# A change to a kernel

A Trainium2 kernel in raw Bass. Each change is traced through the code before it is run; then its result is given, and at the end why.

## The inputs

From the reference program:

~~~python
D_MODEL = 1024
BATCH = 1
SEQ = 512
DEPTH = 2
GRID_W = 64
CTX_LEN = 256
HEAD_DIM = 64
N_MIXERS = 4
GROUP_HEADS = D_MODEL // (N_MIXERS * HEAD_DIM)
GROUP_WIDTH = GROUP_HEADS * HEAD_DIM
KV_HEADS = GROUP_HEADS // 2
KV_WIDTH = KV_HEADS * HEAD_DIM
Q_BLOCK = 128
WINDOW = 128
ROPE_THETA = 10000.0
GLA_DK = HEAD_DIM // 2
GLA_KW = GROUP_HEADS * GLA_DK
GLA_GATE_RANK = 16
GLA_GATE_TAU = 16.0
GLA_CHUNK = 64
MLSTM_CHUNK = 64
D_FF = 4 * D_MODEL
N_MOD = 6
EPS = 1e-6
NEG = -1e30
IN_SPLITS = (GROUP_WIDTH, KV_WIDTH, KV_WIDTH,
             GROUP_WIDTH, KV_WIDTH, KV_WIDTH,
             GLA_KW, GLA_KW, GROUP_WIDTH, GROUP_WIDTH, 2 * GLA_GATE_RANK,
             GROUP_WIDTH, GROUP_WIDTH, GROUP_WIDTH, GROUP_WIDTH,
             2 * GROUP_HEADS, 2 * GROUP_HEADS)
IN_WIDTH = sum(IN_SPLITS)
kernel_name = 'hybrid_parallel_heads_dit_block'
_drawn_inputs = setup_inputs
def setup_inputs(seed: int = 0) -> dict:
    key = jax.random.key(seed)
    ks = jax.random.split(key, 24)
    f32 = jnp.float32
    nrm = lambda k, shape, s: jax.random.normal(k, shape, f32) * s
    D = D_MODEL
    return {
        'x': nrm(ks[0], (BATCH, SEQ, D), 1.0),
        'c': nrm(ks[1], (BATCH, D), 1.0),
        'ctx': nrm(ks[2], (BATCH, CTX_LEN, D), 1.0),
        'c_ctx': nrm(ks[3], (D,), 1.0),
        'w_mod': nrm(ks[4], (DEPTH, D, N_MOD * D), 0.5 * D ** -0.5),
        'b_mod': nrm(ks[5], (DEPTH, N_MOD * D), 0.02),
        'g_norm1': 1.0 + nrm(ks[6], (DEPTH, D), 0.02),
        'g_norm2': 1.0 + nrm(ks[7], (DEPTH, D), 0.02),
        'w_in': nrm(ks[8], (DEPTH, D, IN_WIDTH), D ** -0.5),
        'g_q_a': 1.0 + nrm(ks[9], (DEPTH, HEAD_DIM), 0.02),
        'g_k_a': 1.0 + nrm(ks[10], (DEPTH, HEAD_DIM), 0.02),
        'g_q_b': 1.0 + nrm(ks[11], (DEPTH, HEAD_DIM), 0.02),
        'g_k_b': 1.0 + nrm(ks[12], (DEPTH, HEAD_DIM), 0.02),
        'sink_b': nrm(ks[13], (DEPTH, GROUP_HEADS), 0.5),
        'w_gla_gate': nrm(ks[14], (DEPTH, 2, GLA_GATE_RANK, GLA_KW), GLA_GATE_RANK ** -0.5),
        'b_gla_gate': nrm(ks[15], (DEPTH, 2, GLA_KW), 0.1),
        'g_gla_out': 1.0 + nrm(ks[16], (DEPTH, HEAD_DIM), 0.02),
        'b_mlstm_i': nrm(ks[17], (DEPTH, 2, GROUP_HEADS), 0.1),
        'b_mlstm_f': 3.0 + nrm(ks[18], (DEPTH, 2, GROUP_HEADS), 0.5),
        'g_mlstm_out': 1.0 + nrm(ks[19], (DEPTH, HEAD_DIM), 0.02),
        'w_out': nrm(ks[20], (DEPTH, D, D), D ** -0.5),
        'w_mlp1': nrm(ks[21], (DEPTH, D, D_FF), D ** -0.5),
        'w_mlp2': nrm(ks[22], (DEPTH, D_FF, D), D_FF ** -0.5),
    }
def setup_inputs(seed=0):
    import zlib
    import numpy as np
    out = dict(_drawn_inputs(seed))
    spreads = {}
    factors = {'g_norm1': 6.718,
     'g_norm2': 4.381,
     'g_q_a': 8.0,
     'g_k_a': 8.0,
     'g_q_b': 8.0,
     'g_k_b': 8.0,
     'sink_b': 8.0,
     'b_gla_gate': 8.0,
     'g_gla_out': 8.0,
     'b_mlstm_i': 64.0,
     'g_mlstm_out': 64.0}
    for name, (base, spread) in spreads.items():
        noise = np.random.default_rng([zlib.crc32(name.encode()), seed]).standard_normal(out[name].shape)
        drawn = base * np.exp(spread * noise) if base else spread * noise
        out[name] = __import__('jax').numpy.asarray(drawn.astype(out[name].dtype))
    for name, factor in factors.items():
        out[name] = (out[name] * factor).astype(out[name].dtype)
    return out
~~~

## The kernel

This version passes the check below. Parts that the changes do not touch are left out, as marked.

~~~python
import numpy as np
import concourse.bass as bass
from concourse import mybir
F32 = mybir.dt.float32
F32R = mybir.dt.float32r
BF16 = mybir.dt.bfloat16
U8 = mybir.dt.uint8
ALU = mybir.AluOpType
ACT = mybir.ActivationFunctionType
AX_X = mybir.AxisListType.X
P = 128
D_MODEL = 1024
# ... lines 13 to 18 left out
KD = D_MODEL // P
TILES = T // P
LAT_TILES = SEQ // P
# ... lines 22 to 28 left out
WC = 256
MOD_SLOTS = N_MOD * D_MODEL // WC
IN_SLOTS = 12
OUT_SLOTS = D_MODEL // WC
QUARTERS = 4
BLOCKS = 4
PROJ = IN_SLOTS + OUT_SLOTS
LAYER_SLOTS = PROJ + QUARTERS * 2 * BLOCKS
PHASES = 14
FIRST_MODS = 8
# ... lines 39 to 41 left out
IN_MODS = len(MOD_AT)
OUT_MODS = (8, 0)
Q_MODS = 2
# ... lines 45 to 63 left out
C_IDENT, C_BLOCK, C_SWAP = 0, P, 2 * P
# ... lines 65 to 83 left out
class Tally:
    def __init__(self):
        self.n = 0
        self.term = None
    def add(self, k=1):
        self.n += k
        return self.at(0)
    def at(self, back):
        v = self.n + back
        return v if self.term is None else self.term + v
    def enter(self, i, per):
        self.start, self.per = self.n, per
        if i is not None:
            self.term = i * per
    def leave(self, times):
        assert self.n - self.start == self.per, (self.n, self.start, self.per)
        self.n = self.start + self.per * times
        self.term = None
def build(nc, x_in, ctx_in, w_big, w_mod, vecs, consts, gla_gate, rows, out):
    def place(name, off, shape, dt=F32):
        return nc.alloc_sbuf_tensor_at(name, [P] + list(shape), dt, offset=off)
    base = (nc.sbuf_base + 63) // 64 * 64
    cur = [base]
    def keep(name, shape, dt=F32):
        size = int(np.prod(shape)) * {F32: 4, F32R: 4, BF16: 2, U8: 1}[dt]
        off = cur[0]
# ... lines 110 to 152 left out
    block = cst[:, C_BLOCK:C_BLOCK + P]
# ... lines 154 to 159 left out
    TB = T * 4
    RH = cur[0]
    RS = RH + KD * TB
    RU = RS + KD * TB
    RV = RU + 16 * TB
# ... lines 165 to 173 left out
    first_mod = [place(f"first_mod{j}", a, [KD, WC]) for j, a in enumerate(first_at)]
# ... lines 175 to 197 left out
    HALF = T // 2
    OPB = 4 * HALF * 4
    op_at = (RU + KD * TB, RU + KD * TB + 2 * OPB, RV + OPB)
    op_hi = [place(f"op_hi{r}", a, [4, HALF], F32R) for r, a in enumerate(op_at)]
    op_lo = [place(f"op_lo{r}", a + OPB, [4, HALF], F32R) for r, a in enumerate(op_at)]
    op_t = [place(f"op_t{r}", a + OPB, [4, HALF]) for r, a in enumerate(op_at)]
    t2b = place("t2b", RV, [4, HALF])
    mod_part2 = place("mod_part2", RV + 3 * OPB, [WC])
    sqt = [hid[:, 2 * i:2 * i + 2, HALF:T] for i in range(2)]
    sqa = [hid[:, 2 * i:2 * i + 2, 0:HALF] for i in range(2)]
    raw_m = place("raw_m", RS, [KD, WC])
# ... lines 209 to 250 left out
    ps = nc.alloc_psum_tensor("ps", [P, 4096], F32)
    x_keep = nc.dram_tensor("x_keep", (P, KD * T), F32).ap()
# ... lines 253 to 258 stand in the diff
        return ps[:, 2048:4096].rearrange("p (h c) -> p h c", h=4)[:, :, 0:nt * P]
    def pair(g, a=0, n=1024):
        return bank(2 * (g % 2), a, n)
    S = {}
    def sem(name):
        if name not in S:
            S[name] = nc.alloc_semaphore(name)
        return S[name]
# ... lines 267 to 276 left out
    MLP_MODS = FIRST_MODS + IN_MODS + OUT_MODS[0]
    MODS_1 = MLP_MODS + QUARTERS * Q_MODS
# ... lines 279 to 282 left out
    def chunk(t, c_):
        return wide(t)[:, :, 256 * c_:256 * c_ + 256]
# ... lines 285 to 291 stand in the diff
        h = n_q(l) // 2
        return [(0, th * h, (th + 1) * h)]
# ... lines 294 to 325 left out
    def slot_done(w):
        l = min(w // PROJ, 1)
        s_ = w - PROJ * l
        return l * (2 * PROJ - 1 + 2 * PHASES * QUARTERS) + 2 * (s_ + 1) - (1 if s_ >= 1 else 0)
# ... lines 330 to 350 left out
        at = level_half(bb[d], l, li, d)[:, :, h - 1 if d == 0 else 0]
        return bc(at, h)
    blk = nc.Block()
    with blk:
        @blk.sync
        def _(sp):
# ... lines 357 to 359 left out
            for j in range(TILES):
                src = x_in[cols(j), :] if j < LAT_TILES else ctx_in[cols(j - LAT_TILES), :]
                sp.dma_start(xin[j][:], src).then_inc(sem(f"tile_landed{j}"), 16)
            mods = Tally()
            los, sums, wts = Tally(), Tally(), Tally()
            def load_mod(idx, to=raw[1]):
                if mods.term is not None or mods.n > 0:
                    sp.wait_ge(sem("mod_summed"), mods.at(0))
                sp.dma_start(to[:], idx).then_inc(sem("mod_landed"), 16)
                mods.add()
            def load_w(idx, w):
                if w == PROJ:
                    sp.wait_ge(sem("mw_lo"), 2 * PHASES * (QUARTERS - 1) + 24)
# ... lines 373 to 380 left out
            def load_row(i):
# ... lines 382 to 384 left out
                sp.dma_start(row_w, w_mod[MODS_1 + i // 2][:, at:at + D_MODEL]).then_inc(sem("row_landed"), 16)
            def load_block(name, i, part):
                b = ("11", "12", "21", "22").index(name)
                n = PROJ + part * BLOCKS + b
# ... lines 389 to 402 stand in the diff
            load_w(wslot(1), 1)
            sp.wait_ge(sem("cs_ready"), 1)
            sp.dma_start(cs_row.rearrange("o (k p) -> p (o k)", p=P), cs[:, :, 0],
                         allow_slow_non_contiguous=True).then_inc(sem("row_landed"), 16)
            load_mod(mslot(FIRST_MODS + 1))
            for l in range(DEPTH):
# ... lines 409 to 443 left out
                sp.wait_ge(sem("big_done"), slot_done(w0 + IN_SLOTS))
                load_block("21", 0, 0)
                load_block("22", 0, 0)
                load_mod(mslot(out_mod(l, 2)))
                load_mod(mslot(out_mod(l, 3)))
                sp.wait_ge(sem("lo_ready"), PROJ)
                load_block("11", 0, 0)
                for k in range(4, OUT_MODS[0]):
                    load_mod(mslot(out_mod(l, k)))
# ... lines 453 to 491 stand in the diff
                sp.dma_start(row_c, cs_row.to_broadcast([P, D_MODEL])).then_inc(sem("row_landed"), 16)
                load_row(0)
                load_w(wslot(LAYER_SLOTS + 1), PROJ + 1)
                sp.wait_ge(sem("x_done"), 8 + 14 * QUARTERS)
# ... lines 496 to 501 left out
        def _(gp):
            def low(n, r, raw_r=0):
                gp.wait_ge(sem("hi_ready"), n)
                nc.gpsimd.tensor_tensor(w_lo[r][:], raw[raw_r][:], w_hi[r][:].bitcast(F32),
                                        ALU.subtract).then_inc(sem("lo_ready"), 1)
# ... lines 507 to 570 left out
        def _(act):
            big = Tally()
# ... lines 573 to 582 left out
                    act.wait_ge(sem("big_done"), i * 16 + slot_done(w - 2))
# ... lines 584 to 586 left out
                        act.wait_ge(sem("big_done"), slot_done(PROJ - 1) + 2 * PHASES * QUARTERS - 2 * (PROJ + 1 - w))
                    elif w >= 2:
                        act.wait_ge(sem("big_done"), slot_done(w - 2))
# ... lines 590 to 595 left out
            own = Tally()
# ... lines 597 to 640 left out
                        ins.then_inc(sem("op_hi"), 1)
# ... lines 642 to 685 left out
            def gla_step(l, q):
# ... lines 687 to 701 left out
                def widest(hf):
# ... lines 703 to 705 left out
                    for a in range(2):
                        r = slice(64 * a, 64 * a + 64)
                        t0 = 64 - 64 * a
                        dst = sacc[r, :, j0 * P:(j0 + nt) * P].rearrange("p h (t c) -> p h t c", c=P)
                        src = heads_of(nt)[r].rearrange("p h (t c) -> p h t c", c=P)
# ... lines 711 to 803 left out
                            act.wait_ge(sem("big_done"), big.at(0))
# ... lines 805 to 814 left out
            def attention(l):
# ... lines 816 to 819 left out
                act.wait_ge(sem("big_done"), big.at(0))
                def probs(u, hb):
                    m, j, p = pairs[u]
                    lo, _, _ = key_span(m, j)
# ... lines 824 to 828 left out
                def evac(u):
                    m, j, _ = pairs[u]
# ... lines 831 to 902 left out
            def plain_quarter(n_t, w0, i, last):
# ... lines 904 to 907 left out
                for s in range(QW1 + QW2):
                    for m in range(2):
                        g = 2 * s + m
                        big.add()
                        if s < QW1:
                            act.wait_ge(sem("big_done"), big.at(0))
# ... lines 914 to 923 left out
            landed_n, sums, tsum, hev, xd = Tally(), Tally(), Tally(), Tally(), Tally()
            landed_n.n = 16
            def high_w(P_, c_):
                p, r, part = P_ % 7, P_ % 2, P_ // 7
                if p in (0, 1, 6):
                    name = {0: "11", 1: "12", 6: "22"}[p]
                    act.wait_ge(tile_landed(name), landed_n.at(16 * (part + 1)))
                    src = chunk(mlp_raw[name], c_)
                else:
                    act.wait_ge(sem("mw_sum"), sums.at(8 * part + {2: (3, 4), 3: (5, 7), 4: (1, 2), 5: (6, 8)}[p][c_]))
                    src = chunk(w_sum[r], c_) if p in (2, 3) else chunk(mlp_raw[{4: "11", 5: "12"}[p]], c_)
                act.wait_ge(sem("big_done"), big.at(2 * (P_ - 2) + c_ + 1))
                nc.scalar.activation(chunk(w_hi[r], c_), src, ACT.Copy).then_inc(sem("mw_hi"), 1)
            def mlp_quarter(l, n_t, first, last, norm_next=False):
# ... lines 938 to 950 stand in the diff
                            act.wait_ge(sem("hid_sq"), T_("hsq").at({0: 2, 1: 8, 5: 4}[p]))
# ... lines 952 to 959 stand in the diff
                    if P_ in (0, 2, 3):
                        act.wait_ge(sem("big_done"), big.at(2 * P_ + c_ + 1))
                        nc.scalar.activation(at, banks_of(P_, c_, h), ACT.Copy).then_inc(sem("kept"), 1)
                    elif P_ in (1, 4, 5, 6):
                        if P_ == 6:
                            act.wait_ge(sem("big_done"), big.at(2 * P_ + c_ + 1))
                        else:
                            act.wait_ge(sem("hid_ev"), hev.at(2 * PAST_SUMS.index(P_) + c_ + 1))
# ... lines 968 to 970 left out
                def square_x(P_, c_):
                    nh, th = LAST_OF_X[P_]
                    act.wait_ge(sem("x_done"), xd.at(2 * (P_ - 7) + c_ + 1))
# ... lines 974 to 980 stand in the diff
                                         ACT.Square).then_inc(sem("sq_ready"), 1)
                    sq[th] += 1
                for P_ in range(PHASES):
                    if P_ + 1 < PHASES or not last:
                        high_w(P_ + 1, 1)
                    past_sums(P_ - 1, 1)
                    done = 8 if P_ == 10 else P_ - 1
# ... lines 988 to 996 stand in the diff
                    past_sums(P_, 0)
                if norm_next:
                    split_hi(PROJ)
                    square_x(13, 0)
                    nc.scalar.activation(tbl[:, 0:1], eps[:], ACT.Ln)
                    rstd(slice(HALF, T), bank(5, 0, HALF))
# ... lines 1003 to 1006 left out
            for l in range(DEPTH):
# ... lines 1008 to 1021 left out
                for s in range(OUT_SLOTS):
# ... lines 1023 to 1025 left out
                    elif s == 2 and l == 0:
                        act.wait_ge(sem("big_done"), slot_done(w0 + IN_SLOTS + 2))
# ... lines 1028 to 1032 left out
                if l == DEPTH - 1:
                    norm(l, 2, n_t, x_total, split=MLP_1 + 1)
                    with act.Fori(0, QUARTERS - 1) as i:
                        big.enter(i, 16)
                        T_("sq2").enter(i, 8)
                        plain_quarter(n_t, MLP_1, i, False)
                    big.leave(QUARTERS - 1)
                    T_("sq2").leave(QUARTERS - 1)
                    plain_quarter(n_t, MLP_1 + 8 * (QUARTERS - 1), None, True)
# ... lines 1042 to 1048 stand in the diff
                        if t is not own:
# ... lines 1050 to 1055 stand in the diff
                    mlp_quarter(l, n_t, False, False)
                    counted()
                for t, per in looped:
                    t.leave(QUARTERS - 2)
                mlp_quarter(l, n_t, False, True, True)
                counted()
                x_total += 14 * QUARTERS
        @blk.vector
        def _(dve):
# ... lines 1065 to 1067 left out
            big = Tally()
            own = Tally()
            def step(ins):
                ins.then_inc(sem("dve_step"), 1)
                dve.wait_ge(sem("dve_step"), own.add())
# ... lines 1073 to 1192 left out
            def tokens(l, s, m):
                g = group_of(s, m)
                dve.wait_ge(sem("big_done"), big.at(0))
                j0, n = token_tiles(l, s, m)
                src = pair(g, 0, n * 256).rearrange("p (j c) -> p j c", j=n)
# ... lines 1198 to 1202 left out
                elif s == VD_SLOT:
                    dst = vd1[:, j0:j0 + n, :, 0:64]
                    src = pair(g, 0, n * 256).rearrange("p (j h c) -> p j h c", j=n, h=4)
# ... lines 1206 to 1208 left out
            def gla_step(l, q):
# ... lines 1210 to 1224 left out
                elif q == 13:
# ... lines 1226 to 1228 left out
                    for d in range(2):
                        v.tensor_copy(dex[:, d, :], ends[d])
                        last = v.tensor_tensor(ex[:, d, :].rearrange("p (j t) -> p j t", t=P), bc(ends[d], P),
# ... lines 1232 to 1343 left out
            def mlstm_gates(l, part):
# ... lines 1345 to 1368 left out
                elif part in (2, 3):
                    if part == 2:
                        step(v.tensor_tensor(r1[R, :], gates[R, :], gates[F, :], ALU.subtract))
                    for s in range(TILES // 2 * (part - 2), TILES // 2 * (part - 1)):
# ... lines 1373 to 1380 left out
                        if s < TILES - 1:
                            for d in range(2):
# ... lines 1383 to 1386 left out
                                last = v.tensor_tensor(mp[r, jn:jn + 1], gates[f, e:e + 1], gates[r, e:e + 1], ALU.add)
# ... lines 1388 to 1420 left out
            def attention(l):
# ... lines 1422 to 1425 left out
                def maxima(u, hb):
                    m, j, p = pairs[u]
                    lo, _, _ = key_span(m, j)
# ... lines 1429 to 1451 left out
                def sums(jj):
                    m, _, _ = pairs[2 * jj]
# ... lines 1454 to 1459 left out
                def tile_out(jj):
                    m, j, _ = pairs[2 * jj]
# ... lines 1462 to 1487 left out
            def mlstm(l):
# ... lines 1489 to 1494 left out
                for s in range(TILES):
# ... lines 1496 to 1512 left out
                    for d in range(2):
                        j = ORDER[d][s]
                        if s < TILES - 1:
                            dve.wait_ge(sem("ud_done"), T_("ud").add())
                            for p_ in range(2):
                                last = v.scalar_tensor_tensor(
# ... lines 1519 to 1562 left out
                dve.wait_ge(sem("big_done"), big.add())
# ... lines 1564 to 1591 left out
            sums, los, his, ophi, tsum, hsq, kept, xd, land = [Tally() for _ in range(9)]
            land.n = 16
            def norm_mlp(l, n_t):
# ... lines 1595 to 1603 left out
                for k in range(KD):
# ... lines 1605 to 1608 left out
                    if 2 <= k < 6:
                        dve.wait_ge(sem("op_hi"), ophi.n + k - 1)
                        v.tensor_tensor(op_lo[0][:, k - 2, 0:h], h_mlp[:, k - 2, 0:h],
                                        op_hi[0][:, k - 2, 0:h].bitcast(F32), ALU.subtract).then_inc(sem("op_lo"), 1)
                dve.wait_ge(sem("rstd_ready"), T_("rstd").add())
# ... lines 1614 to 1620 stand in the diff
                dve.wait_ge(tile_landed("21"), land.at(16 * (n + 1)))
# ... lines 1622 to 1634 stand in the diff
                    else:
# ... lines 1636 to 1649 stand in the diff
                p, r = P_ % 7, P_ % 2
                dve.wait_ge(sem("mw_hi"), his.at(2 * P_ + c_ + 1))
                src = chunk(w_sum[r], c_) if p in (2, 3) else chunk(
# ... lines 1653 to 1662 stand in the diff
                elif p == 3:
                    src = t2b[:, :, 0:h]
# ... lines 1665 to 1671 stand in the diff
                def evict(P_, c_):
                    if P_ < 7 and P_ not in PAST_SUMS:
                        return
                    dve.wait_ge(sem("big_done"), big.at(2 * P_ + c_ + 1))
                    if P_ < 7:
                        nh, th, n = {1: (0, 0, 0), 4: (1, 1, 2), 5: (0, 1, 4)}[P_]
                        dst = hid[:, 4 * nh + 2 * c_:4 * nh + 2 * c_ + 2, th * h:(th + 1) * h]
                        dve.wait_ge(sem("kept"), kept.at(n + c_ + 1))
                        v.tensor_tensor(dst, banks_of(P_, c_, h), dst, ALU.add).then_inc(sem("hid_ev"), 1)
                    else:
                        nh, th = {7: (0, 0), 8: (0, 0), 9: (1, 1), 10: (0, 1), 11: (1, 1), 12: (0, 1), 13: (1, 0)}[P_]
                        dve.wait_ge(sem("x_done"), xd.at(2 * (P_ - 7) + c_ - 1))
# ... lines 1684 to 1691 left out
                def s1(part, c_):
                    dve.wait_ge(tile_landed("22"), land.at(16 * (part + 1)))
                    dve.wait_ge(sem("big_done"), big.at(PHASES * part + c_ + 1))
                    v.tensor_tensor(chunk(w_sum[part], c_), chunk(raw21, c_), chunk(raw22, c_),
                                    ALU.add).then_inc(sem("mw_sum"), 1)
                def s2_s4(part, c_):
                    dve.wait_ge(sem("big_done"), big.at(PHASES * part + 2 + c_ + 1))
                    dve.wait_ge(sem("mw_sum"), sums.at(8 * part + 2))
                    s2 = chunk(w_sum[1 - part], c_)
                    v.tensor_tensor(s2, chunk(raw22, c_), chunk(raw[0], c_), ALU.subtract).then_inc(sem("mw_sum"), 1)
                    dve.wait_ge(sem("mw_sum"), sums.at(8 * part + (5, 7)[c_]))
                    dve.wait_ge(sem("mw_lo"), los.at(PHASES * part + 2 + c_ + 1))
                    at = chunk(raw[1], c_)
                    v.tensor_tensor(at, at, s2, ALU.subtract).then_inc(sem("mw_sum"), 1)
# ... lines 1706 to 1718 left out
                for P_ in range(PHASES):
                    part, p = P_ // 7, P_ % 7
                    after = P_ + 1 if P_ + 1 < PHASES or not last else None
# ... lines 1722 to 1724 left out
                        mod_result(0)
                    if p == 1:
# ... lines 1727 to 1745 stand in the diff
                        low_w(after, 1)
                    if P_ == 6 or P_ == 13 and not last:
# ... lines 1748 to 1751 left out
                    if norm_next and P_ == 13:
                        add_sq(4, 1, 1)
# ... lines 1754 to 1761 stand in the diff
                        s1(part, 0)
                    elif p == 1:
# ... lines 1764 to 1771 left out
            for l in range(DEPTH):
# ... lines 1773 to 1799 left out
                if l == DEPTH - 1:
                    norm(l, 2, n_t)
                    looped = [(big, 16), (T_("relu"), 8), (T_("hh2"), 8), (T_("xd"), 8)]
                    with dve.Fori(0, QUARTERS - 1) as i:
                        for t, per in looped:
                            t.enter(i, per)
                        plain_quarter(l, n_t)
                    for t, per in looped:
                        t.leave(QUARTERS - 1)
# ... lines 1809 to 1817 stand in the diff
                    for t, per in plain:
# ... lines 1819 to 1824 stand in the diff
                    mlp_quarter(l, n_t, i, False, False)
                    counted()
                for t, per in looped:
                    t.leave(QUARTERS - 2)
                mlp_quarter(l, n_t, QUARTERS - 1, False, True, norm_next=True)
                counted()
                T_("xd").n = xd.n
# ... lines 1832 to 1837 left out
        def _(pe):
# ... lines 1839 to 1857 left out
            mods, copies, wts = Tally(), Tally(), Tally()
            def mod_rows_of(at, w):
                for k in range(KD):
                    g = k % 4
                    ins = mm(ps[32 * g:32 * g + 32, at:at + WC], csw[:, k, :], w[:, k, :],
                             start=(k < 4), stop=(k >= KD - 4))
# ... lines 1864 to 1870 stand in the diff
                for m in range(2 * FIRST_MODS):
                    ins = mm(bank(6, 2 * m, 2), mod_rows[:, m * P:(m + 1) * P], row2, start=True, stop=True)
                ins.then_inc(sem("mod_cols"), 1)
            def mod_rows_sum(at=7 * 512 + 256, src=raw[1]):
                pe.wait_ge(sem("mod_landed"), mods.at(1) * 16)
                mod_rows_of(at, src).then_inc(sem("mod_summed"), 1)
            def mod_columns(to=bank(6, 0, 4)):
                mods.add()
# ... lines 1879 to 1896 left out
                            ins.then_inc(sem("big_done"), 1)
# ... lines 1898 to 1907 left out
                        ins.then_inc(sem("big_done"), 1)
# ... lines 1909 to 2066 left out
                            ins.then_inc(sem("big_done"), 1)
# ... lines 2068 to 2071 left out
            def attention(l):
# ... lines 2073 to 2078 left out
                def scores(u):
# ... lines 2080 to 2082 left out
                    ra, rb = slice(0, 64), slice(64, 128)
# ... lines 2084 to 2104 left out
                def transposes(u):
                    m, j, p = pairs[u]
                    lo, keys, _ = key_span(m, j)
# ... lines 2108 to 2123 left out
                def values(u):
                    m, j, p = pairs[u]
                    _, keys, _ = key_span(m, j)
# ... lines 2127 to 2249 left out
                                    ins.then_inc(sem("big_done"), 1)
# ... lines 2251 to 2263 left out
            def plain_quarter(n_t):
                for s in range(QW1 + QW2):
                    r = s % 2
                    pe.wait_ge(sem("lo_ready"), wts.add())
                    for m in range(2):
                        g = 2 * s + m
                        if g < 2:
                            if g == 0:
                                pe.wait_ge(sem("x_done"), T_("xd").at(0))
                        elif g < 10:
                            pe.wait_ge(sem("relu_done"), T_("relu").at(g - 9 if s >= QW1 else -1))
                        else:
                            pe.wait_ge(sem("x_done"), T_("xd").at(-1))
# ... lines 2277 to 2282 left out
                        else:
                            if g == 2 * QW1:
                                feature_group(g, r, m, (hid_hi, hid_lo), n_t, (sem("hid_ready"), T_("hid").at(0)))
                                T_("hid").add(8)
                            else:
# ... lines 2288 to 2296 stand in the diff
                def term(g, k):
                    for q, (w, hl) in enumerate(w3):
                        ins = mm(bank(base + g, 0, h), wide(w)[:, k, g * P:(g + 1) * P], ops[hl][:, k, 0:h],
                                 start=(p in FRESH and k == 0 and q == 0), stop=(k == 3 and q == 2),
                                 skip_group_check=True)
                    return ins
                for c_ in range(2):
                    pe.wait_ge(sem("mw_lo"), wlo.at(2 * P_ + c_ + 1))
                    if P_ in (1, 8) and c_ == 1:
                        pe.wait_ge(sem("mod_out"), mods_out.at(1))
                    if P_ in (0, 1):
                        pe.wait_ge(sem("x_done"), xd.at((-1, -3)[P_] + c_))
                    elif P_ in (2, 6, 8):
                        pe.wait_ge(sem("hid_ev"), hev.at({2: 0, 6: 2, 8: 4}[P_] + c_ + 1))
                    elif P_ == 4:
                        pe.wait_ge(sem("kept"), kept.at(4 + c_ + 1))
                    elif P_ == 7:
# ... lines 2314 to 2326 stand in the diff
                    ins.then_inc(sem("big_done"), 1)
# ... lines 2328 to 2336 stand in the diff
                    elif P_ == 7:
                        mod_columns()
                mod_columns()
            def half_sum(th):
                pe.wait_ge(sem("acc_added"), T_("acc").add(4 if th == 1 else 2))
                all_ones = ones[:, 0:1].to_broadcast([P, P])
                for a in range(2):
                    ins = mm(bank(4 + th, 0, HALF), all_ones, sqa[th][:, a, :], start=(a == 0), stop=(a == 1))
                ins.then_inc(sem("ms_ready"), 1)
            for l in range(DEPTH):
# ... lines 2347 to 2368 left out
                if l == DEPTH - 1:
                    T_("h").add(KD)
                    looped = [(wts, 8), (T_("relu"), 8), (T_("hid"), 8), (T_("xd"), 8)]
                    with pe.Fori(0, QUARTERS - 1) as i:
                        for t, per in looped:
                            t.enter(i, per)
                        plain_quarter(n_t)
                    for t, per in looped:
                        t.leave(QUARTERS - 1)
# ... lines 2378 to 2393 stand in the diff
                if j >= 2:
                    pe.wait_ge(sem("out_ready"), j - 1)
# ... lines 2396 to 2413 left out
    at, c = {}, 0
    for n, w in names:
        at[n] = np.arange(c, c + w)
# ... lines 2417 to 2465 left out
def kernel(**inputs):
# ... lines 2467 to 2470 left out
    slots, mods, vrows, gate, row_list = [], [], [a["c"][0].reshape(KD, P), a["c_ctx"].reshape(KD, P)], [], []
# ... lines 2472 to 2504 left out
~~~

## The check

Each version is built for the chip and then run in the instruction-level simulator with its race detector on. The run must end, and the outputs must be finite and agree with the reference within bounds. A version can fail by a data race, a semaphore race, a deadlock, NaN or inf, wrong values, a read of memory that it has not written, or a refusal by the build. The simulator fills memory that was never written with NaN and refuses most reads of bytes that still belong to an earlier tile.

## Change 1, to the kernel above

~~~diff
--- before.py
+++ after.py
@@ -253,6 +253,7 @@
     cs_row = nc.dram_tensor("cs_row", (1, D_MODEL), F32).ap()
     row_w = raw[1][:].rearrange("p k m -> p (k m)")[:, 0:D_MODEL]
     row_c = raw[1][:].rearrange("p k m -> p (k m)")[:, D_MODEL:2 * D_MODEL]
+    op_cache = nc.dram_tensor("op_cache", (7, 2, P, 4 * HALF), F32).ap()
     def bank(b, a=0, n=512):
         return ps[:, b * 512 + a:b * 512 + a + n]
     def heads_of(nt):
@@ -285,7 +286,12 @@
     def part_of(t, kh, th, n_t):
         return t[:, 4 * kh:4 * kh + 4, th * (n_t // 2):(th + 1) * (n_t // 2)]
     def op_user_before(P_):
-        return {0: -2, 1: -1, 2: -3}.get(P_, P_ - 3)
+        return {0: -3, 1: -2, 2: -1, 7: 5, 8: 6, 9: 4}.get(P_, P_ - 3)
+    def buf(P_):
+        return P_ % 3 if P_ < 7 else (P_ + 1) % 3
+    def slot_landed(j):
+        return sem(f"slot_landed{j}")
+    IN_BUF = (3, 2, 2)
     def x_spans(l, th):
         if l == 0 and th == 1:
             return [(0, T // 2, SEQ), (1, SEQ, T)]
@@ -389,14 +395,15 @@
                 if isinstance(i, int):
                     src = wslot(n + 2 * BLOCKS * i)
                 else:
-                    src = w_big[bass.ds(i * (2 * BLOCKS) + n, 1)].rearrange("o p (k m) -> p (o k) m", k=KD)
+                    src = w_big[bass.ds(i[0] * (2 * BLOCKS) + n + 2 * BLOCKS * i[1], 1)].rearrange(
+                        "o p (k m) -> p (o k) m", k=KD)
                 sp.dma_start(mlp_raw[name][:], src).then_inc(tile_landed(name), 16)
             def wslot(n):
                 return w_big[n].rearrange("p (k m) -> p k m", k=KD)
             def mslot(n):
                 return w_mod[n].rearrange("p (k m) -> p k m", k=KD)
             for j in range(FIRST_MODS):
-                sp.dma_start(first_mod[j][:], mslot(j)).then_inc(sem(f"first_mod_landed{j}"), 16)
+                sp.dma_start(first_mod[j][:], mslot(j)).then_inc(slot_landed(j), 16)
             sp.dma_start(cload[:], consts[:, C_KEEP:C_ALL]).then_inc(sem("masks_landed"), 16)
             load_w(wslot(0), 0)
             load_mod(mslot(FIRST_MODS))
@@ -453,39 +460,74 @@
                 sp.wait_ge(sem("d_ready"), 1)
                 load_mod(mslot(MLP_MODS), raw_m)
                 load_block("12", 0, 0)
-                def mlp_loads(i, last):
+                bigs = Tally()
+                bigs.n = slot_done(PROJ - 1)
+                def mlp_loads(i, off, first, last):
                     def mod(j):
-                        if isinstance(i, int):
-                            load_mod(mslot(MLP_MODS + Q_MODS * i + j), raw_m)
+                        if i is None:
+                            load_mod(mslot(MLP_MODS + Q_MODS * off + j), raw_m)
                         else:
-                            load_mod(w_mod[bass.ds(i * Q_MODS + (MLP_MODS + j), 1)]
+                            load_mod(w_mod[bass.ds(i * Q_MODS + (MLP_MODS + Q_MODS * off + j), 1)]
                                      .rearrange("o p (k m) -> p (o k) m", k=KD), raw_m)
-                    for part in range(2):
-                        to = (i, 1) if part == 0 else (i + 1, 0)
-                        if part == 1:
-                            mod(1)
-                            if last:
-                                break
-                        sp.wait_ge(sem("mw_sum"), sums.at(8 * part + 4))
-                        load_block("21", *to)
-                        sp.wait_ge(sem("mw_lo"), los.at(PHASES * part + 10))
-                        load_block("11", *to)
-                        sp.wait_ge(sem("mw_lo"), los.at(PHASES * part + 12))
-                        load_block("12", *to)
-                        sp.wait_ge(sem("mw_lo"), los.at(PHASES * part + 14))
-                        load_block("22", *to)
-                        if part == 1:
-                            mod(2)
+                    def block(name, ahead, part):
+                        load_block(name, off + ahead if i is None else (i, off + ahead), part)
+                    def op_store(P_):
+                        sp.wait_ge(sem("op_lo"), 4 + P_)
+                        for x, t in enumerate((op_hi, op_lo)):
+                            sp.dma_start(op_cache[P_, x].rearrange("p (k t) -> p k t", k=4),
+                                         t[buf(P_)][:].bitcast(F32)).then_inc(slot_landed(buf(P_)), 16)
+                    def op_load(P_, ahead=0):
+                        sp.wait_ge(sem("big_done"), bigs.at(2 * op_user_before(P_) + 2 + 2 * PHASES * ahead))
+                        for x, t in enumerate((op_hi, op_lo)):
+                            sp.dma_start(t[buf(P_)][:].bitcast(F32),
+                                         op_cache[P_, x].rearrange("p (k t) -> p k t", k=4)).then_inc(slot_landed(buf(P_)), 16)
+                    def operand(P_):
+                        if first:
+                            op_store(P_)
+                        elif P_ >= 3:
+                            op_load(P_)
+                    operand(0)
+                    operand(1)
+                    operand(2)
+                    operand(3)
+                    sp.wait_ge(sem("mw_sum"), sums.at(4))
+                    block("21", 0, 1)
+                    operand(4)
+                    operand(5)
+                    sp.wait_ge(sem("mw_lo"), los.at(10))
+                    block("11", 0, 1)
+                    operand(6)
+                    sp.wait_ge(sem("mw_lo"), los.at(12))
+                    block("12", 0, 1)
+                    sp.wait_ge(sem("mw_lo"), los.at(14))
+                    block("22", 0, 1)
+                    for j in range(1, Q_MODS):
+                        mod(j)
+                    if not last:
+                        sp.wait_ge(sem("mw_sum"), sums.at(8 + 4))
+                        block("21", 1, 0)
+                        sp.wait_ge(sem("mw_lo"), los.at(PHASES + 10))
+                        block("11", 1, 0)
+                        sp.wait_ge(sem("mw_lo"), los.at(PHASES + 12))
+                        block("12", 1, 0)
+                        op_load(0, 1)
+                        sp.wait_ge(sem("mw_lo"), los.at(PHASES + 14))
+                        block("22", 1, 0)
+                        op_load(1, 1)
+                        mod(Q_MODS)
+                        op_load(2, 1)
                     sums.add(16)
                     los.add(2 * PHASES)
-                looped = [(sums, 16), (los, 2 * PHASES), (mods, Q_MODS)]
-                with sp.Fori(0, QUARTERS - 1) as i:
+                    bigs.add(2 * PHASES)
+                looped = [(sums, 16), (los, 2 * PHASES), (mods, Q_MODS), (bigs, 2 * PHASES)]
+                mlp_loads(None, 0, True, False)
+                with sp.Fori(0, QUARTERS - 2) as i:
                     for t, per in looped:
                         t.enter(i, per)
-                    mlp_loads(i, False)
+                    mlp_loads(i, 1, False, False)
                 for t, per in looped:
-                    t.leave(QUARTERS - 1)
-                mlp_loads(QUARTERS - 1, True)
+                    t.leave(QUARTERS - 2)
+                mlp_loads(None, QUARTERS - 1, False, True)
                 load_w(wslot(LAYER_SLOTS), PROJ)
                 sp.wait_ge(sem("mw_lo"), 2 * PHASES * (QUARTERS - 1) + 26)
                 sp.wait_ge(sem("row_landed"), 16)
@@ -938,13 +980,17 @@
                 h = n_t // 2
                 def high_a(P_):
                     p, part = P_ % 7, P_ // 7
-                    act.wait_ge(sem("big_done"), big.at(2 * op_user_before(P_ % PHASES) + 2 + 2 * PHASES * (P_ // PHASES)))
+                    u = op_user_before(P_)
+                    act.wait_ge(sem("big_done"), big.at(2 * u + 2))
+                    if first and 0 <= u < 7:
+                        act.wait_ge(slot_landed(buf(u)), 16 + 32 * (u // 3 + 1))
+                    t0 = 4 if first and part else 0
                     src_t = h_mlp if part != 1 else hid
                     if p in (2, 4, 6):
-                        act.wait_ge(sem("t_sum"), tsum.at(4 * part + {2: 1, 4: 3, 6: 4}[p]))
-                        src = op_t[P_ % PHASES % 3][:, :, 0:h]
+                        act.wait_ge(sem("t_sum"), tsum.at(t0 + {2: 1, 4: 3, 6: 4}[p]))
+                        src = op_t[buf(P_)][:, :, 0:h]
                     elif p == 3:
-                        act.wait_ge(sem("t_sum"), tsum.at(4 * part + 2))
+                        act.wait_ge(sem("t_sum"), tsum.at(t0 + 2))
                         src = t2b[:, :, 0:h]
                     else:
                         if part == 1:
@@ -952,8 +998,7 @@
                         elif P_ == 1:
                             act.wait_ge(sem("h_mlp"), T_("hm").n)
                         src = part_of(src_t, int(p > 0), int(p == 5), n_t)
-                    nc.scalar.activation(op_hi[P_ % PHASES % 3][:, :, 0:h], src,
-                                         ACT.Copy).then_inc(sem("op_hi"), 4 if p == 0 and part != 1 else 1)
+                    nc.scalar.activation(op_hi[buf(P_)][:, :, 0:h], src, ACT.Copy).then_inc(sem("op_hi"), 1)
                 def past_sums(P_, c_):
                     nh, th = {0: (0, 0), 1: (0, 0), 2: (1, 1), 3: (0, 1), 4: (1, 1), 5: (0, 1), 6: (1, 0)}.get(P_, (0, 0))
                     at = hid[:, 4 * nh + 2 * c_:4 * nh + 2 * c_ + 2, th * h:(th + 1) * h]
@@ -974,7 +1019,7 @@
                     added = sum(max(0, q - 1) for q in sq)
                     to = sqt[c_] if sq[th] else sqa[th]
                     if sq[th]:
-                        act.wait_ge(sem("t_sum"), tsum.at(7))
+                        act.wait_ge(sem("t_sum"), tsum.at(3))
                     if sq[th] and added:
                         act.wait_ge(sem("acc_added"), T_("acc").n + max(1, added - 1))
                     nc.scalar.activation(to, xT[:, 4 * nh + 2 * c_:4 * nh + 2 * c_ + 2, th * h:(th + 1) * h],
@@ -988,9 +1033,9 @@
                     if norm_next and P_ != 9 and done in LAST_OF_X:
                         square_x(done, 0)
                         square_x(done, 1)
-                    if P_ == 0 and not first or 7 <= P_ < 13 or P_ == 13 and not last:
+                    if 6 <= P_ < 13:
                         high_a(P_ + 1)
-                    if P_ < 6:
+                    if P_ < 5 and first:
                         high_a(P_ + 2)
                     if P_ + 2 < PHASES or not last:
                         high_w(P_ + 2, 0)
@@ -1042,7 +1087,7 @@
                     continue
                 norm_mlp(l, n_t)
                 xd.n = x_total
-                looped = [(big, 2 * PHASES), (landed_n, 32), (sums, 16), (tsum, 8), (hev, 6), (own, 8), (xd, 14),
+                looped = [(big, 2 * PHASES), (landed_n, 32), (sums, 16), (tsum, 4), (hev, 6), (own, 8), (xd, 14),
                           (T_("hsq"), 8)]
                 def counted():
                     for t, per in looped:
@@ -1050,6 +1095,7 @@
                             t.add(per)
                 mlp_quarter(l, n_t, True, False)
                 counted()
+                tsum.add(4)
                 with act.Fori(0, QUARTERS - 2) as i:
                     for t, per in looped:
                         t.enter(i, per)
@@ -1614,7 +1660,7 @@
                 for k in range(KD):
                     scaled(1, k)
                     if k == 3:
-                        low_a(l, n_t, 1)
+                        low_a(l, n_t, 1, True)
                 mod_out(out_mod(0, 7))
                 T_("hm").add(2 * KD)
             def s3(n, c_):
@@ -1622,13 +1668,17 @@
                 dve.wait_ge(sem("mw_lo"), los.at(PHASES * n + c_ + 1))
                 at = chunk(raw[0], c_)
                 v.tensor_tensor(at, at, chunk(raw21, c_), ALU.subtract).then_inc(sem("mw_sum"), 1)
-            def t_sum(l, n_t, part, n, ahead=0):
+            def t_sum(l, n_t, part, n, first):
                 h = n_t // 2
                 src = hid if part else h_mlp
+                t0 = 4 if first and part else 0
                 if n != 2:
                     P_ = 7 * part + {1: 2, 3: 4, 4: 6}[n]
-                    to = op_t[P_ % 3][:, :, 0:h]
-                    dve.wait_ge(sem("big_done"), big.at(2 * op_user_before(P_) + 2 + 2 * PHASES * ahead))
+                    to = op_t[buf(P_)][:, :, 0:h]
+                    u = op_user_before(P_)
+                    dve.wait_ge(sem("big_done"), big.at(2 * u + 2))
+                    if first and 0 <= u < 7:
+                        dve.wait_ge(slot_landed(buf(u)), 16 + 32 * (u // 3 + 1))
                 if n == 1:
                     if part:
                         dve.wait_ge(sem("hid_sq"), hsq.at(6))
@@ -1636,14 +1686,14 @@
                         dve.wait_ge(sem("h_mlp"), T_("hm").n)
                     a, b = part_of(src, 0, 1, n_t), part_of(src, 0, 0, n_t)
                 elif n == 2:
-                    dve.wait_ge(sem("t_sum"), tsum.at(4 * part + 1))
-                    to, a, b = t2b[:, :, 0:h], part_of(src, 1, 1, n_t), op_t[(7 * part + 2) % 3][:, :, 0:h]
+                    dve.wait_ge(sem("t_sum"), tsum.at(t0 + 1))
+                    to, a, b = t2b[:, :, 0:h], part_of(src, 1, 1, n_t), op_t[buf(7 * part + 2)][:, :, 0:h]
                 elif n == 3:
                     a, b = part_of(src, 1, 1, n_t), part_of(src, 0, 1, n_t)
                 else:
                     if part:
                         dve.wait_ge(sem("hid_sq"), hsq.at(8))
-                    dve.wait_ge(sem("t_sum"), tsum.at(4 * part + 3))
+                    dve.wait_ge(sem("t_sum"), tsum.at(t0 + 3))
                     a, b = part_of(src, 1, 0, n_t), t2b[:, :, 0:h]
                 v.tensor_tensor(to, a, b, ALU.subtract).then_inc(sem("t_sum"), 1)
             def low_w(P_, c_):
@@ -1653,10 +1703,10 @@
                     mlp_raw[{0: "11", 1: "12", 4: "11", 5: "12", 6: "22"}[p]], c_)
                 v.tensor_tensor(chunk(w_lo[r], c_), src, chunk(w_hi[r], c_).bitcast(F32),
                                 ALU.subtract).then_inc(sem("mw_lo"), 1)
-            def low_a(l, n_t, P_):
+            def low_a(l, n_t, P_, first):
                 h = n_t // 2
-                p, r = P_ % 7, P_ % PHASES % 3
-                dve.wait_ge(sem("op_hi"), ophi.at(4 + P_ if P_ < PHASES else 21))
+                p, r = P_ % 7, buf(P_)
+                dve.wait_ge(sem("op_hi"), ophi.at(4 + P_ if first else P_ - 6))
                 lo = op_lo[r][:, :, 0:h]
                 if p in (2, 4, 6):
                     src = op_t[r][:, :, 0:h]
@@ -1665,7 +1715,7 @@
                 else:
                     src = part_of(hid if P_ // 7 == 1 else h_mlp, int(p > 0), int(p == 5), n_t)
                 v.tensor_tensor(lo, src, op_hi[r][:, :, 0:h].bitcast(F32),
-                                ALU.subtract).then_inc(sem("op_lo"), 4 if P_ == PHASES else 1)
+                                ALU.subtract).then_inc(sem("op_lo"), 1)
             def mlp_quarter(l, n_t, i, first, last, norm_next=False):
                 h = n_t // 2
                 mt = modt[l][:].rearrange("p (m c) -> p m c", c=2)
@@ -1727,19 +1777,20 @@
                         s1(part, 1)
                     elif p == 2:
                         s2_s4(part, 1)
-                        t_sum(l, n_t, part, 3)
-                    elif p == 4:
-                        t_sum(l, n_t, part, 4)
+                        if first or part:
+                            t_sum(l, n_t, part, 3, first)
+                    elif p == 4 and (first or part):
+                        t_sum(l, n_t, part, 4, first)
                     if P_ == 7:
-                        t_sum(l, n_t, 1, 1)
+                        t_sum(l, n_t, 1, 1, first)
                     if after is not None:
                         low_w(after, 0)
-                    if P_ == 0 and not first or P_ >= 7 and after is not None:
-                        low_a(l, n_t, P_ + 1)
-                    if p == 0:
-                        t_sum(l, n_t, part, 2)
-                    if P_ < 6:
-                        low_a(l, n_t, P_ + 2)
+                    if 6 <= P_ < 13:
+                        low_a(l, n_t, P_ + 1, first)
+                    if p == 0 and (first or part):
+                        t_sum(l, n_t, part, 2, first)
+                    if P_ < 5 and first:
+                        low_a(l, n_t, P_ + 2, first)
                     if P_ == 7:
                         mod_copy(rows)
                     if after is not None:
@@ -1754,8 +1805,6 @@
                         add_sq(5, 1, 0)
                         add_sq(6, 1, 1)
                     evict(P_, 0)
-                    if P_ == 12 and not last:
-                        t_sum(l, n_t, 0, 1, 1)
                     if P_ == 13:
                         mod_copy(rows)
                     if p == 0:
@@ -1809,9 +1858,9 @@
                     plain_quarter(l, n_t)
                     continue
                 norm_mlp(l, n_t)
-                t_sum(l, n_t, 0, 1)
+                t_sum(l, n_t, 0, 1, True)
                 xd.n = T_("xd").n
-                plain = [(big, 2 * PHASES), (sums, 16), (los, 2 * PHASES), (his, 2 * PHASES), (ophi, 17), (tsum, 8), (hsq, 8),
+                plain = [(big, 2 * PHASES), (sums, 16), (los, 2 * PHASES), (his, 2 * PHASES), (ophi, 7), (tsum, 4), (hsq, 8),
                          (kept, 6), (xd, 14), (land, 32)]
                 looped = plain + [(mod_n, Q_MODS), (sum_n, Q_MODS)]
                 def counted():
@@ -1819,6 +1868,7 @@
                         t.add(per)
                 mlp_quarter(l, n_t, 0, True, False)
                 counted()
+                ophi.add(10), tsum.add(4)
                 with dve.Fori(0, QUARTERS - 2) as i:
                     for t, per in looped:
                         t.enter(i, per)
@@ -1864,7 +1914,7 @@
                 return ins
             def first_mods(a, b):
                 for j in range(a, b):
-                    pe.wait_ge(sem(f"first_mod_landed{j}"), 16)
+                    pe.wait_ge(slot_landed(j), 16)
                     mod_rows_of(j * WC, first_mod[j]).then_inc(sem("mod_used"), 1)
             def first_mods_columns():
                 pe.wait_ge(sem("mod_rows_ready"), 2)
@@ -2288,9 +2338,10 @@
                                 feature_group(g, r, m, (hid_hi, hid_lo), n_t)
                             T_("xd").add()
             wlo, oplo, hev, hsq, kept, xd = [Tally() for _ in range(6)]
-            def product(P_, n_t):
+            opl = [Tally() for _ in range(3)]
+            def product(P_, n_t, first):
                 h = n_t // 2
-                p, r, ra = P_ % 7, P_ % 2, P_ % 3
+                p, r, ra = P_ % 7, P_ % 2, buf(P_)
                 base = 4 if p in Y_PHASES else 0
                 ops = (op_hi[ra], op_lo[ra])
                 w3 = ((w_hi[r], 0), (w_hi[r], 1), (w_lo[r], 0))
@@ -2314,13 +2365,16 @@
                         pe.wait_ge(sem("hid_sq"), hsq.at(6 + c_ + 1))
                     elif P_ in (9, 11, 13):
                         pe.wait_ge(sem("x_done"), xd.at({9: 2, 11: 6, 13: 8}[P_] + c_ + 1))
-                    if P_ == 0:
+                    if P_ == 0 and first:
                         for k in range(4):
                             pe.wait_ge(sem("op_lo"), oplo.at(k + 1))
                             for g in (2 * c_, 2 * c_ + 1):
                                 ins = term(g, k)
                     else:
-                        pe.wait_ge(sem("op_lo"), oplo.at(4 + P_))
+                        if first or P_ >= 7:
+                            pe.wait_ge(sem("op_lo"), oplo.at(4 + P_ if first else P_ - 6))
+                        else:
+                            pe.wait_ge(slot_landed(ra), opl[ra].at(32 * (P_ // 3 + 1)))
                         for g in (2 * c_, 2 * c_ + 1):
                             for k in range(4):
                                 ins = term(g, k)
@@ -2328,9 +2382,9 @@
                     if (P_, c_) == (13, 0):
                         pe.wait_ge(sem("x_done"), xd.at(12))
                         mod_rows_sum(7 * 512, raw_m)
-            def mlp_quarter(l, n_t):
+            def mlp_quarter(l, n_t, first):
                 for P_ in range(PHASES):
-                    product(P_, n_t)
+                    product(P_, n_t, first)
                     if P_ == 6:
                         pe.wait_ge(sem("hid_ev"), hev.at(6))
                         mod_rows_sum(7 * 512, raw_m)
@@ -2378,16 +2432,24 @@
                     plain_quarter(n_t)
                     continue
                 xd.n = T_("xd").n
-                plain = [(wlo, 2 * PHASES), (oplo, 17), (hev, 6), (hsq, 8), (kept, 6), (xd, 14)]
+                plain = [(wlo, 2 * PHASES), (oplo, 7), (hev, 6), (hsq, 8), (kept, 6), (xd, 14)]
+                plain += [(opl[r], 32 * IN_BUF[r]) for r in range(3)]
                 looped = plain + [(mods, Q_MODS), (mods_out, Q_MODS), (copies, Q_MODS)]
-                with pe.Fori(0, QUARTERS) as i:
+                def counted():
+                    for t, per in plain:
+                        t.add(per)
+                mlp_quarter(l, n_t, True)
+                counted()
+                oplo.add(10)
+                for t in opl:
+                    t.add(16)
+                with pe.Fori(0, QUARTERS - 1) as i:
                     for t, per in looped:
                         t.enter(i, per)
-                    mlp_quarter(l, n_t)
-                    for t, per in plain:
-                        t.add(per)
+                    mlp_quarter(l, n_t, False)
+                    counted()
                 for t, per in looped:
-                    t.leave(QUARTERS)
+                    t.leave(QUARTERS - 1)
                 T_("xd").n = xd.n
             pe.wait_ge(sem("x_done"), T_("xd").n)
             for j in range(LAT_TILES):
~~~

### Trace

1. Hunks in order.
- New DRAM scratch `op_cache`, shape (7, 2, P, 4*HALF).
- `op_user_before` gets a new map; new `buf`, `slot_landed{j}`, `IN_BUF = (3, 2, 2)`.
- `load_block` takes a pair (i, offset); `first_mod_landed` is renamed `slot_landed`.
- SP `mlp_loads`: quarter 0 peeled; `op_store` copies `op_hi`/`op_lo` to `op_cache`, `op_load` copies them back; new tally `bigs`.
- ACT `high_a`: uses `buf`, waits on `slot_landed`, `op_hi` always +1, `tsum` 4 per quarter plus 4 once; part-0 operands only in the first quarter.
- DVE `t_sum`, `low_a`: `first` flag, `slot_landed` wait, `ophi` 7 (+10), `tsum` 4 (+4); the ahead `t_sum` is removed.
- PE `product`: waits `op_lo` or `slot_landed(ra)`; quarter 0 peeled; tallies `opl[r]`.

2. Buffer map. `buf` for P 0..13 gives 0,1,2,0,1,2,0,2,0,1,2,0,1,2. Previous user of the same buffer: 7←5, 8←6, 9←4, 10←7, 11←8, 12←9, 13←10. Across quarters, P0←11 (-3), P1←12 (-2), P2←13 (-1). All match `op_user_before`. Part-0 phases per buffer: buf 0 has {0,3,6}, buf 1 {1,4}, buf 2 {2,5}, which is `IN_BUF`.

3. Shapes and dtype. HALF = 384; `op_cache[P_, x]` viewed as k=4 is [128, 4, 384], the whole `op_hi` tile. With l = 0, h = n_t/2 is 384 (`x_spans` reaches T), so every stored column was written. Both sides are F32 through `.bitcast(F32)`. The Trainium skill, "DMA: Bandwidth & Descriptors", says an F32R destination casts and needs GpSimd; the bitcast makes it a plain copy, legal from SP.

4. Counts of `op_hi`/`op_lo`. First quarter: 4 for P0 in `norm_mlp`, then P1, P2..6 (`P_ < 5 and first`), P7..13 (`6 <= P_ < 13`): 17 = 7 + 10. After P the count is 4 + P, as waited. Later quarters: 7 increments, P7 gives base + 1 = `P_ - 6`. `t_sum`: 8 in the first quarter, 4 later, matching 4 (+4); `square_x` waits at(3) in the last quarter, the third part-1 sum, the old at(7).

5. Stores against overwrites. `op_store(P)` waits `op_lo` ≥ 4+P, and `low_a` waited `op_hi`, so both tiles are complete. `high_a(3)`: u = 0, waits `slot_landed0` ≥ 16+32 = 48, the first-mod load plus two stores. Can store 3 help meet 48? It needs `op_lo` ≥ 7, which comes after `high_a(3)`, so it cannot. `high_a(6)`: u = 3, 80; `high_a(8)`: u = 6, 112; `high_a(7)`: u = 5, buf 2, 80; `high_a(9)`: u = 4, 80. DVE `t_sum` writes `op_t`, which aliases `op_lo`, for P4 (48 on slot 1), P6 (80 on slot 0), P9 (80 on slot 1), with the same waits. `low_a` writes follow `op_hi`, hence ACT's wait. These overwrites are ordered.

6. PE thresholds for loads. After quarter 0, `opl[0].n` = 96+16 = 112, and 80 for the other two. Quarter 1: P0 waits 144, P3 176, P6 208; P1 112, P4 144; P2 112, P5 144. These are the sums of the DMAs. `op_load(3)` waits `big_done` ≥ base+2, the end of product 0, so it cannot feed the 144. Loop: enter at 112, per 96; i = 2 gives 192+112+32 = 336 = 16+96·3+32. `leave` asserts hold: `counted` adds 96/64/64.

7. SBUF write-after-read for loads. `op_load(0, 1)` waits `bigs.at(-6+2+28)` = base+24, product 11 done, the last reader of buf 0, after ACT's and DVE's writes for P11. `op_load(1,1)` base+26 and `op_load(2,1)` base+28 match products 12 and 13. `bigs.n` starts at `slot_done(PROJ-1)` = 31, the value ACT also uses at its line with `slot_done(PROJ - 1) + 2 * PHASES * QUARTERS`. Part-1 writes in later quarters, such as `high_a(7)`, wait for product 5, which waited for load 5. Closed.

8. DRAM read-after-write: is each `op_cache[P]` store complete before its load? The Trainium skill, "DMA: Bandwidth & Descriptors", states that the same queue does not order two DMAs; a chain through the completion semaphore is needed. SP never waits on `slot_landed` itself, so the chain must be indirect.
- Load 0: waits `big_done` base+24 of quarter 0. Product 3 waited `op_lo` ≥ 7 ← `low_a(3)` ← `op_hi` ← `high_a(3)`, issued after `slot_landed0` ≥ 48. Ordered.
- Load 1: `high_a(4)` waited `slot_landed1` ≥ 48; load 2: `high_a(5)` waited `slot_landed2` ≥ 48; both precede product 12.
- Loads 3..6 are issued in quarter 1, after product 13 of quarter 0. Stores 3, 4, 5, 6 were waited by `high_a(6)`, `(9)`, `(7)`, `(8)`, all ahead of products that complete earlier. PE matmuls complete in program order per the Trainium skill, "TensorE: Matmul & The Clock Gate".
All seven loads read written, landed bytes.

9. Deadlock on SP, quarter 0. `operand(3)` needs `op_lo` ≥ 7 from `low_a(3)` in DVE phase 1; its inputs are blocks loaded before `mlp_loads` and store 0. `operand(4)` needs `low_a(4)` in phase 2, after `t_sum` 3 and store 1. `operand(5)` needs phase 3, `operand(6)` phase 4, after store 3 (already issued). Does DVE need block 11 or 21 of part 1 before that? `s3` sits under `P_ == 6`, `high_w(7, 0)` comes in phase 5, after `high_a(6)` in phase 4. `high_a(7)` (phase 6) needs store 5, issued; `high_a(8)` needs store 6, issued before block 12. No cycle.

10. SP, later quarters. Loads 3 and 4 need products 0 and 1, load 5 product 2, load 6 product 3. `mw_sum` at(4) comes in phase 1 without load 4. `mw_lo` at(10) needs `high_w(4,1)`, which waits `big` 2·2+2, product 2, needing load 2 from the previous quarter. `op_load(2,1)` needs product 13, needing nothing later on SP; `mod(Q_MODS)` precedes it and waits the sum after (13,0), which is issued before it blocks. Product 0 of the next quarter needs load 0 and block 11, both earlier.

11. Indices. Loop trip i = 0, off = 1: block part 1 reads n+8; ahead reads n+16; `mod(1)` reads MLP_MODS+3. The last quarter runs with off = 3, loads 3..6, block part 1 and `mod(1)`. `mods` counts 2 per loop trip. The order of `mod(1)` after block 22 of part 1 is unchanged.

12. Removed work. The ahead `t_sum` and `high_a(14)`, `low_a(14)` carried waits on `big_done` and `op_hi` for their own writes. Moving `high_a(7)`/`low_a(7)` to phase 6: it waits product 5 and `hid_sq` at(2), raised earlier by ACT's `past_sums`; the squaring lines are left out. `t2b` rewrite in later quarters: its readers `high_a(10)`, `low_a(10)`, `t_sum` 4 lie a quarter back, behind `big_done` waits. `h_mlp` is unchanged across quarters, so cached operands equal recomputed ones bit for bit.

13. Renamed semaphore: first-mod loads give 16 on slots 0..7; PE's wait at 16 comes long before the first store.

14. Weighing. No certain fault was found. The riskiest access is the load from `op_cache`, closed only indirectly by `act.wait_ge(slot_landed(buf(u)), 16 + 32 * (u // 3 + 1))`. Residual risk is the detector's view of that chain or an unprinted wait. The forecast is a pass.

Verdict before the run: it passes the check (chance of passing: 77 in 100).

### Result

The version passed the check. It also gave the right result on a Trainium2 chip.

## Why change 1 passed

A near version read memory that it had not written, or went out of bounds:

~~~text
RuntimeError: Attempt to read data for sbuf tensor op_all0_155 (id: 112) accessed memory that's potentially conflicting with
  - op_hi0_146 (line 104, 
~~~

From that version to this one (the hunks that bear on the fault; 4 others are left out):

~~~diff
--- before.py
+++ after.py
@@ -202,5 +202,4 @@
     op_lo = [place(f"op_lo{r}", a + OPB, [4, HALF], F32R) for r, a in enumerate(op_at)]
     op_t = [place(f"op_t{r}", a + OPB, [4, HALF]) for r, a in enumerate(op_at)]
-    op_all = [place(f"op_all{r}", a, [2 * 4 * HALF]) for r, a in enumerate(op_at)]
     t2b = place("t2b", RV, [4, HALF])
     mod_part2 = place("mod_part2", RV + 3 * OPB, [WC])
@@ -255,5 +254,5 @@
     row_w = raw[1][:].rearrange("p k m -> p (k m)")[:, 0:D_MODEL]
     row_c = raw[1][:].rearrange("p k m -> p (k m)")[:, D_MODEL:2 * D_MODEL]
-    op_cache = nc.dram_tensor("op_cache", (7, P, 2 * 4 * HALF), F32).ap()
+    op_cache = nc.dram_tensor("op_cache", (7, 2, P, 4 * HALF), F32).ap()
     def bank(b, a=0, n=512):
         return ps[:, b * 512 + a:b * 512 + a + n]
@@ -475,8 +474,12 @@
                     def op_store(P_):
                         sp.wait_ge(sem("op_lo"), 4 + P_)
-                        sp.dma_start(op_cache[P_], op_all[buf(P_)][:]).then_inc(slot_landed(buf(P_)), 16)
+                        for x, t in enumerate((op_hi, op_lo)):
+                            sp.dma_start(op_cache[P_, x].rearrange("p (k t) -> p k t", k=4),
+                                         t[buf(P_)][:].bitcast(F32)).then_inc(slot_landed(buf(P_)), 16)
                     def op_load(P_, ahead=0):
                         sp.wait_ge(sem("big_done"), bigs.at(2 * op_user_before(P_) + 2 + 2 * PHASES * ahead))
-                        sp.dma_start(op_all[buf(P_)][:], op_cache[P_]).then_inc(slot_landed(buf(P_)), 16)
+                        for x, t in enumerate((op_hi, op_lo)):
+                            sp.dma_start(t[buf(P_)][:].bitcast(F32),
+                                         op_cache[P_, x].rearrange("p (k t) -> p k t", k=4)).then_inc(slot_landed(buf(P_)), 16)
                     def operand(P_):
                         if first:
~~~

The change holds because every byte sent to `op_cache` is read under the name that last wrote it. The rule comes from the check: the simulator refuses most reads of bytes that still belong to another tile.

The near version placed `op_all{r}` at the same offset `a` as `op_hi{r}`, spanning both halves, and stored with `sp.dma_start(op_cache[P_], op_all[buf(P_)][:])`. ScalarE had written the first half of those bytes as `op_hi` and VectorE the second half as `op_lo`, and no printed line writes `op_all` before that store. The message names the pair: `op_all0_155` against `op_hi0_146`. The only printed line that reads `op_all` is the one in `op_store`, and `op_store(0)` is its first call on buffer 0. The addresses coincide, so the fault is likely one of the checker alone; no chip run of the near version is shown.

This version loops `for x, t in enumerate((op_hi, op_lo))` and moves `t[buf(P_)][:].bitcast(F32)`. `op_t` also overlays `op_lo`, but `low_a` (for P0, the subtraction in `norm_mlp`) writes `op_lo` last, and `sp.wait_ge(sem("op_lo"), 4 + P_)` waits for that write.

The other weak point is store before load. As step 8 of the trace notes, one queue does not order two DMAs where the later reads what the earlier writes. The order comes from `act.wait_ge(slot_landed(buf(u)), 16 + 32 * (u // 3 + 1))`: 48 is the first-mod load plus the two DMAs of one `op_store`, and `op_load` waits on `big_done` downstream of it.

The trace in hindsight. Steps 5 and 8 decided it; the thresholds 48, 80, 112, 144 and 336 recount correctly. The trace never tested the risk that the near run exposes, whether the stores read under the name that wrote the bytes; step 3 checked only columns and dtype, and step 5 noted the `op_t` alias only for overwrites. Left-out lines carried step 3 (HALF = 384, `n_t`), step 4 (P1's `op_hi` increment and the four first increments), step 9 (`s3` under `P_ == 6`) and step 12 (who raises `hid_sq`). The pass settles step 14's doubt: the detector accepts the indirect chain.

To carry over. When a change adds a DMA that saves or reloads hand-placed SBUF tiles, check that it reads the bytes under the tensor name that last wrote them, not through a new overlay at the same offset. Then follow each store's completion semaphore to the wait ahead of its load.
